# A change to a kernel

A Trainium2 kernel in raw Bass. Each change is traced through the code before it is run; then its result is given, and at the end why.

## The inputs

From the reference program:

~~~python
D_MODEL = 1024
BATCH = 1
SEQ = 128
DEPTH = 1
DEC_BATCH = 1
DEC_SEQ = 512
PAST_LEN = 128
GRID_W = 64
D_RNN = D_MODEL
RNN_HEADS = 16
RNN_BLOCK = D_RNN // RNN_HEADS
RG_CONV_W = 4
RG_C = 8.0
D_CONV = D_MODEL
CONV_K = 31
N_EXPERTS = 16
EC_CAPACITY = 2
D_FF_E = 2 * D_MODEL
D_IN = D_RNN + 2 * D_CONV + 2 * D_MODEL
EPS = 1e-6
kernel_name = 'hybrid_rglru_conformer_ecmoe_diffusion_step'
_drawn_inputs = setup_inputs
def setup_inputs(seed: int = 0) -> dict:
    key = jax.random.key(seed)
    ks = jax.random.split(key, 32)
    f32 = jnp.float32
    nrm = lambda k, shape, s: jax.random.normal(k, shape, f32) * s
    u = jax.random.uniform(ks[12], (DEPTH, 2, D_RNN), f32, minval=0.9, maxval=0.999)
    a0 = u ** (1.0 / RG_C)
    lam = jnp.log(a0) - jnp.log1p(-a0)
    return {
        'x_prompt': nrm(ks[0], (BATCH, SEQ, D_MODEL), 1.0),
        'x_sample': nrm(ks[1], (DEC_BATCH, DEC_SEQ, D_MODEL), 1.0),
        'state_rglru': nrm(ks[2], (DEC_BATCH, DEPTH, 2, D_RNN), 0.5),
        'c': nrm(ks[3], (DEC_BATCH, D_MODEL), 1.0),
        'c_ctx': nrm(ks[4], (D_MODEL,), 1.0),
        'norm1_g': 1.0 + nrm(ks[5], (DEPTH, D_MODEL), 0.02),
        'norm2_g': 1.0 + nrm(ks[6], (DEPTH, D_MODEL), 0.02),
        'w_mod': nrm(ks[7], (DEPTH, D_MODEL, 6 * D_MODEL), 0.5 * D_MODEL ** -0.5),
        'b_mod': nrm(ks[8], (DEPTH, 6 * D_MODEL), 0.01),
        'w_in': nrm(ks[9], (DEPTH, D_MODEL, D_IN), D_MODEL ** -0.5),
        'rnn_conv_w': nrm(ks[10], (DEPTH, RG_CONV_W, D_RNN), RG_CONV_W ** -0.5),
        'rnn_conv_b': nrm(ks[11], (DEPTH, D_RNN), 0.01),
        'rnn_gate_w': nrm(ks[13], (DEPTH, 2, 2, RNN_HEADS, RNN_BLOCK, RNN_BLOCK), RNN_BLOCK ** -0.5),
        'rnn_gate_b': nrm(ks[14], (DEPTH, 2, 2, D_RNN), 0.01),
        'rnn_lambda': lam,
        'w_rnn_out': nrm(ks[15], (DEPTH, D_RNN, D_MODEL), D_RNN ** -0.5),
        'conv_dw_w': nrm(ks[16], (DEPTH, CONV_K, D_CONV), CONV_K ** -0.5),
        'conv_dw_b': nrm(ks[17], (DEPTH, D_CONV), 0.01),
        'conv_ln_g': 1.0 + nrm(ks[18], (DEPTH, D_CONV), 0.02),
        'conv_ln_b': nrm(ks[19], (DEPTH, D_CONV), 0.01),
        'w_conv_out': nrm(ks[20], (DEPTH, D_CONV, D_MODEL), D_CONV ** -0.5),
        'w_out': nrm(ks[21], (DEPTH, D_MODEL, D_MODEL), D_MODEL ** -0.5),
        'w_router': nrm(ks[22], (DEPTH, D_MODEL, N_EXPERTS), D_MODEL ** -0.5),
        'w_e1': nrm(ks[23], (DEPTH, N_EXPERTS, D_MODEL, D_FF_E), D_MODEL ** -0.5),
        'w_e3': nrm(ks[24], (DEPTH, N_EXPERTS, D_MODEL, D_FF_E), D_MODEL ** -0.5),
        'w_e2': nrm(ks[25], (DEPTH, N_EXPERTS, D_FF_E, D_MODEL), D_FF_E ** -0.5),
        'final_norm_g': 1.0 + nrm(ks[26], (D_MODEL,), 0.02),
    }
def setup_inputs(seed=0):
    import zlib
    import numpy as np
    out = dict(_drawn_inputs(seed))
    spreads = {}
    factors = {'norm1_g': 5.482,
     'norm2_g': 8.0,
     'rnn_gate_b': 8.0,
     'conv_dw_b': 8.0,
     'conv_ln_g': 8.0,
     'conv_ln_b': 8.0,
     'final_norm_g': 2.781}
    for name, (base, spread) in spreads.items():
        noise = np.random.default_rng([zlib.crc32(name.encode()), seed]).standard_normal(out[name].shape)
        drawn = base * np.exp(spread * noise) if base else spread * noise
        out[name] = __import__('jax').numpy.asarray(drawn.astype(out[name].dtype))
    for name, factor in factors.items():
        out[name] = (out[name] * factor).astype(out[name].dtype)
    return out
~~~

## The kernel

This version passes the check below. Parts that the changes do not touch are left out, as marked.

~~~python
from contextlib import ExitStack
import concourse.bass as bass
from concourse import mybir
P = 128
D = 1024
KD = D // P
NP, NS = 128, 512
N = NP + NS
NT = N // P
HALF = N // 2
GRID_W = 64
GRID_H = NS // GRID_W
TAPS4 = 4
TAPS31 = 31
MID = TAPS31 // 2
E = 16
FF = 2 * D
KF = FF // P
CAP_P = 2 * NP // E
CAP_S = 2 * NS // E
CAP = CAP_S + CAP_P
# ... lines 22 to 27 stand in the diff
ALU = mybir.AluOpType
ACT = mybir.ActivationFunctionType
AX = mybir.AxisListType
F32 = mybir.dt.float32
F32R = mybir.dt.float32r
U32 = mybir.dt.uint32
C_BMOD, C_N1, C_N2, C_LNG, C_LNB, C_TAB = 0, 48, 56, 64, 72, 80
G_STATE, G_RCB, G_CDB, G_RCW, G_GB, G_LAM, G_CDW, G_NLAM = 0, 2, 3, 4, 8, 12, 14, 45
NG = 47
NCOLS = C_TAB + 8 * NG
SLOT = 4096
NSLOT = 6
# ... lines 40 to 43 left out
class Steps:
    def __init__(self, eng, sem):
        self.eng, self.sem, self.n = eng, sem, 0
    def did(self, ins):
        ins.then_inc(self.sem, 1)
        self.n += 1
    def wait(self, back=0):
        if self.n > back:
            self.eng.wait_ge(self.sem, self.n - back)
    def restart(self):
        self.wait()
# ... lines 55 to 70 left out
def trunk_layer(nc, a):
# ... lines 72 to 85 left out
    xn_dram = nc.dram_tensor("xn_dram", [N, D], F32, kind="Internal").ap()
    acc_dram = nc.dram_tensor("acc_dram", [N, D], F32, kind="Internal").ap()
    with ExitStack() as ctx:
        place = {}
        def sb(name, shape, dt=F32):
            place[name] = -(-nc.sbuf_base // 32) * 32
            return ctx.enter_context(nc.sbuf_tensor(name, shape, dt))
        def rounded(name, under, at, *shape):
            return nc.alloc_sbuf_tensor_at(name, [P, *shape], F32R, offset=place[under] + 4 * at)
        def sem(name):
            return ctx.enter_context(nc.semaphore(name))
        ring = sb("ring", [P, NSLOT * SLOT])
        uT = sb("uT", [P, KD, N])
        xr = sb("xr", [P, NT, D])
# ... lines 100 to 103 left out
        gw = sb("gw", [P, 2, 4, P])
        cols = sb("cols", [P, NCOLS])
        cur = sb("cur", [P, NG, 2])
        cur_taps = sb("cur_taps", [P, G_RCW + 1 - G_RCB, 2])
        modc = sb("modc", [P, 48, 2])
        a1 = sb("a1", [P, KD, 2])
        a2 = sb("a2", [P, KD, 2])
        ident = sb("ident", [P, P])
        ones = sb("ones", [P, P])
        vecs = sb("vecs", [P, 4, P])
        c_rows = sb("c_rows", [2 * KD, P])
        mod_tiles = sb("mod_tiles", [4 * 16, P])
        silu_c = sb("silu_c", [P, KD, 4])
        silu_parts = sb("silu_parts", [P, KD, 4], F32R)
        sp = sb("sp", [P, 5, 16])
        ln_sq = sb("ln_sq", [P, 2, N])
        last = sb("last", [P, 2, KD])
        last_t = sb("last_t", [16, P])
        wr = sb("wr", [P, KD, E])
# ... lines 123 to 132 stand in the diff
        idx_s = sb("idx_s", [CAP, 1], U32)
        ps = ctx.enter_context(nc.psum_tensor("ps", [P, 8, 512], F32))
        turned_merged = ps[:, 5:7, :].rearrange("p b c -> p (b c)")[:, 0:N]
        def flat(t):
            return t[:, :, :].rearrange("p a b -> p (a b)")
        ya_f, cu_f = flat(ya), flat(cu)
        def slot(s, n=1):
            return ring[:, s * SLOT:(s + n) * SLOT]
        def temps(at, *shape):
# ... lines 142 to 144 left out
            v = ring[:, TEMPS + at:TEMPS + at + n]
# ... lines 146 to 150 left out
        at = 0
        lr_r = temps(at, 2, 2, LX)
        lr_i = temps(at + 4 * LX, 2, 2, LX)
        lr_a = temps(at + 8 * LX, 2, 2, LX)
        lr_q = temps(at + 12 * LX, 2, 2, LX)
        at = 16 * LX
        glu = temps(at, 2, N)
# ... lines 158 to 167 stand in the diff
        u_hi = rounded("u_hi", "xr", 0, KD, N)
        u_lo = rounded("u_lo", "uT", 0, KD, N)
        m_lo = rounded("m_lo", "uT", 0, KD, N)
        a_lo = rounded("a_lo", "ring", WA_OFF, 3, KD, 256)
        a_hi = [rounded(f"a_hi{n}", "ring", c, KD, 256) for n, c in enumerate((6 * D, 22 * D))]
        ya_lo = rounded("ya_lo", "ya", 0, KD, N)
        yb_lo = rounded("yb_lo", "cu", 0, KD, N)
        xn2 = ring[:, at + 2 * NT * D:at + 3 * NT * D].rearrange("p (t d) -> p t d", t=NT)
        b_raw = ring[:, 2 * D:6 * D].rearrange("p (n k c) -> p n k c", n=4, k=2)
        b_lo = rounded("b_lo", "ring", 2 * D, 4, 2, 512)
        b_hi = [rounded(f"b_hi{n}", "ring", c, 2, 512) for n, c in enumerate((0, D, 6 * D, 7 * D))]
# ... lines 179 to 181 left out
        mod_lo = rounded("mod_lo", "ring", 0, 4, 2, 2 * D)
        mod_hi = rounded("mod_hi", "ring", 4 * SLOT, 2, 2, 2 * D)
# ... lines 184 to 190 left out
        xe = ya_f[0:CAP, D:2 * D]
# ... lines 192 to 205 left out
        wr_loaded = sem("wr_loaded")
# ... lines 207 to 238 left out
        gate_done = sem("gate_done")
# ... lines 240 to 286 left out
        x2_ready = sem("x2_ready")
        ssq2_ready = sem("ssq2_ready")
        ms2_ready = sem("ms2_ready")
        root2_ready = sem("root2_ready")
        r2_ready = sem("r2_ready")
        xn2_ready = sem("xn2_ready")
        rows_stored = sem("rows_stored")
        vt_turned = sem("vt_turned")
# ... lines 295 to 302 stand in the diff
        soft_turned = sem("soft_turned")
        top_ready = sem("top_ready")
        top_turned = sem("top_turned")
        idx_ready = sem("idx_ready")
        w_loaded = [sem(f"w_loaded{s}") for s in range(NSLOT)]
        unit_hi = sem("unit_hi")
        unit_split = sem("unit_split")
# ... lines 310 to 314 left out
        xe_loaded = sem("xe_loaded")
# ... lines 316 to 361 left out
        def _(eng):
# ... lines 363 to 369 left out
            def load_a(i, kind):
                eng.dma_start(wa(kind), w_in[:, :, bass.ds(i * 256 + kind * D, 256)]).then_inc(wa_loaded[kind], 16)
# ... lines 372 to 379 left out
            for t in range(NT):
                eng.dma_start(xr[:, t, :], x_prompt if t == 0 else x_sample[t - 1]).then_inc(x_loaded, 16)
            eng.dma_start(wr[:, :, :], w_router).then_inc(wr_loaded, 16)
# ... lines 383 to 389 left out
            with eng.Fori(0, 3) as i:
# ... lines 391 to 393 left out
                eng.wait_ge(gate_done, i * 8 + 8)
# ... lines 395 to 398 left out
            for q in range(36):
# ... lines 400 to 404 left out
                if q == 20:
# ... lines 406 to 413 left out
                    eng.dma_start(bias2, a["b_mod"][0:1, 5 * D:6 * D].broadcast_to([CAP, D])).then_inc(slot_rows_loaded, 16)
                for t in {32: (0,), 33: (1,), 34: (2,), 35: (3, 4)}.get(q, ()):
                    eng.dma_start(xr[:, t, :], x_prompt if t == 0 else x_sample[t - 1]).then_inc(x_reloaded, 16)
# ... lines 417 to 421 left out
            for part in range(2):
                eng.dma_start(g1b[:, part, :], mod_rows[part:part + 1, 2 * D:3 * D].broadcast_to([P, D])).then_inc(rows_loaded, 16)
            eng.dma_start(bias1, a["b_mod"][0:1, 2 * D:3 * D].broadcast_to([P, D])).then_inc(rows_loaded, 16)
# ... lines 425 to 435 left out
            eng.wait_ge(vt_turned, NT)
            eng.wait_ge(rows_stored, 16 * 2 * NT)
            load_chunk(0, 4)
            load_chunk(0, 5)
            eng.dma_start(gf, a["final_norm_g"].rearrange("(o d) -> o d", o=1).broadcast_to([P, D])).then_inc(gf_loaded, 16)
# ... lines 441 to 454 left out
            eng.wait_ge(scattered, 16 * E)
            for t in range(NT):
                eng.dma_start(xr[:, t, :], acc_dram[P * t:P * t + P, :]).then_inc(fin_loaded[t], 16)
            for t in range(NT):
                eng.wait_ge(out_ready, t + 1)
                eng.dma_start(a["y_prompt"][0] if t == 0 else a["y_sample"][0].rearrange("(t p) d -> t p d", p=P)[t - 1],
                              xr[:, t, :]).then_inc(out_stored, 16)
# ... lines 462 to 464 left out
        def _(eng):
# ... lines 466 to 468 left out
            step.wait()
# ... lines 470 to 473 left out
            eng.memset(gw[:, :, :, :], 0.0).then_inc(consts_ready, 1)
            def vec_in(rows, tile, src):
                n = src.shape[0]
                eng.dma_start(vecs[rows:rows + n, tile, :], src).then_inc(vec_loaded, 16)
# ... lines 478 to 495 left out
                eng.dma_start(mod_rows[:, i * (2 * D):(i + 1) * (2 * D)], mod_row).then_inc(mod_row_stored, 16)
            with eng.Fori(0, 4) as i:
                for n in range(4):
                    t, d = n // 2, n % 2
                    eng.wait_ge(gate_sig, i * 8 + (2 * n + 2))
                    eng.wait_ge(xc_ready, i * 2 + (t + 1))
                    eng.tensor_tensor(lr_i[:, t, d, :], lr_i[:, t, d, :], xc[:, t, :], ALU.mult).then_inc(ix_ready, 1)
# ... lines 503 to 508 stand in the diff
                eng.indirect_dma_start(out=xe, out_offset=None, in_=xn_dram,
                                       in_offset=bass.IndirectOffsetOnAxis(ap=idx_g[:, 0:1], axis=0))\
# ... lines 511 to 517 stand in the diff
                eng.wait_ge(xe_loaded, i * 16 + 16)
                gather(i + 1)
                step.did(eng.tensor_copy(idx_s[:, :], idx_t[:, bass.ds(i, 1)]))
                step.wait()
                eng.wait_ge(ye_ready, i + 1)
                eng.indirect_dma_start(out=acc_dram, out_offset=bass.IndirectOffsetOnAxis(ap=idx_s[:, 0:1], axis=0),
                                       in_=ye, in_offset=None, compute_op=ALU.add).then_inc(scattered, 16)
# ... lines 525 to 527 left out
        def _(eng):
            for at, c in ((0, a["c_ctx"]), (KD, a["c"][0])):
                eng.dma_start(c_rows[at:at + KD, :], c.rearrange("(r p) -> r p", p=P)).then_inc(c_loaded, 16)
# ... lines 531 to 534 left out
            step.wait()
            eng.activation(silu_parts[:, :, 0:2].rearrange("p k s -> p s k"), silu_c[:, :, 0:2].rearrange("p k s -> p s k"), ACT.Copy).then_inc(silu_ready, 1)
# ... lines 537 to 543 left out
            def mod_sums(i):
# ... lines 545 to 549 left out
                eng.activation(mod_row.rearrange("s (b c) -> s b c", b=4), ps[0:4, b:b + 4, :], ACT.Copy).then_inc(mod_row_ready, 1)
# ... lines 551 to 555 left out
            for t in range(NT):
                if t:
                    eng.wait_ge(ssq_ready, t)
                eng.activation(xn1[:, t, :], xr[:, t, :], ACT.Square, accum_out=rstat[:, 0, t:t + 1]).then_inc(ssq_ready, 1)
            eng.wait_ge(ms_ready, 1)
            eng.activation(rstat[:, 2, :], rstat[:, 1, :], ACT.Sqrt).then_inc(root_ready, 1)
# ... lines 562 to 564 left out
            for t in range(NT):
                eng.activation(xn1[:, t, :], xr[:, t, :], ACT.Copy, scale=rstat[:, 3, t:t + 1]).then_inc(xn1_ready, 1)
            mod_high(6)
            def ut_part(k):
                eng.wait_ge(xt_turned, k + 1)
                eng.activation(uT[:, k, 0:NP], ps[:, 2 * (k % 2) + 1, 0:NP], ACT.Identity,
                               scale=a1[:, k, 0:1], bias=modc[:, k, 0:1]).then_inc(ut_prompt, 1)
# ... lines 572 to 581 left out
            for h in range(2):
                eng.activation(u_hi[:, 4 * h:4 * h + 4, :], uT[:, 4 * h:4 * h + 4, :], ACT.Copy).then_inc(u_hi_ready, 1)
# ... lines 584 to 586 left out
            step.wait()
            eng.activation(sp[:, 1, :], sp[:, 0, :], ACT.Exp, scale=-1.0).then_inc(exp_lam_ready, 1)
# ... lines 589 to 591 left out
            def a_high(i, kind, first=False):
# ... lines 593 to 597 left out
                eng.activation(a_hi[kind % 2][:, :, :], wa(kind), ACT.Copy).then_inc(a_hi_ready, 1)
# ... lines 599 to 606 left out
            def piece_high(q):
# ... lines 608 to 612 left out
                eng.activation(b_hi[q % 4][:, :, :], b_raw[:, q % 4, :, :], ACT.Copy).then_inc(piece_hi, 1)
# ... lines 614 to 621 left out
            def first_tap(i):
                eng.wait_ge(taps_ready, i + 1)
                eng.wait_ge(xr_copied, i * 2 + 2)
                for t in range(2):
                    eng.activation(xc[:, t, :], xpad[:, t, 0:LX], ACT.Identity, scale=cur_taps[:, G_RCW - G_RCB, t:t + 1],
                                   bias=cur_taps[:, 0, t:t + 1]).then_inc(tap0_ready, 1)
            def act_channels(i, final):
# ... lines 629 to 639 left out
                for n in range(8):
# ... lines 641 to 643 left out
                    eng.wait_ge(gate_done, i * 8 + (n + 1))
                    eng.activation(dst, ps[:, b:b + 2, 0:LX // 2], ACT.Sigmoid,
                                   bias=cur[:, G_GB + 2 * d + g, t:t + 1]).then_inc(gate_sig, 1)
                eng.wait_ge(gate_sig, i * 8 + 8)
                for n in range(4):
# ... lines 649 to 651 left out
                    step.wait(1)
# ... lines 653 to 682 left out
            def yb_high(k0, k1):
                for k in range(k0, k1):
                    eng.wait_ge(ln_scaled, k + 1)
                    for out in (y_hi, cu):
                        ins = eng.activation(out[:, k, :], cu[:, k, :], ACT.Silu, scale=cols[:, C_LNG + k:C_LNG + k + 1],
                                             bias=cols[:, C_LNB + k:C_LNB + k + 1])
# ... lines 689 to 692 left out
            for h in range(2):
                eng.activation(y_hi[:, 4 * h:4 * h + 4, :], ya[:, 4 * h:4 * h + 4, :], ACT.Copy).then_inc(y_hi_ready, 1)
# ... lines 695 to 721 left out
            def merged_high(k):
                eng.wait_ge(mt_turned, k + 1)
                eng.activation(m_hi[:, k, :], turned_merged, ACT.Copy).then_inc(mt_hi_ready, 1)
            for k in range(4):
                merged_high(k)
                piece_high(32 + k)
            merged_high(4)
            piece_high(36)
            merged_high(5)
            merged_high(6)
            piece_high(37)
# ... lines 733 to 767 stand in the diff
                    if free is not None:
                        eng.wait_ge(unit_used, units(*free, half))
                    eng.activation(w_hi[m % 2][:, 2 * half:2 * half + 2, :], chunk(m)[:, 2 * half:2 * half + 2, :],
                                   ACT.Copy).then_inc(unit_hi, 1)
            def hi_xe(n):
                eng.wait_ge(xe_modulated, n)
                eng.activation(xe_hi[:, :, :], xeT[:, :, :], ACT.Copy).then_inc(xe_hi_ready, 1)
# ... lines 775 to 778 left out
            def hi_h(i, half):
                eng.wait_ge(h_turned, i * 2 + (half + 1))
                eng.activation(h_hi[:, 8 * half:8 * half + 8, :].rearrange("p (b k) c -> p b (k c)", b=2),
                               ps[:, 6:8, 0:4 * CAP], ACT.Copy).then_inc(h_hi_ready, 1)
# ... lines 783 to 797 left out
            eng.wait_ge(rows_stored, 16 * 2 * NT)
# ... lines 799 to 805 left out
            for t in range(NT + 1):
                if t < NT:
# ... lines 808 to 810 left out
                    eng.activation(xn1[:, t % 2, :], xr[:, t, :], ACT.Square, accum_out=rstat[:, 0, t:t + 1]).then_inc(fin_ssq, 1)
                if t:
                    eng.wait_ge(fin_ms, t)
                    eng.activation(rstat[:, 2, t - 1:t], rstat[:, 1, t - 1:t], ACT.Sqrt).then_inc(fin_root, 1)
        @block.vector
        def _(eng):
            step = Steps(eng, dve_step)
            def inverse_root(ssq_sem, n, ms_sem, root_sem, t0, t1):
                eng.wait_ge(ssq_sem, n)
                eng.tensor_scalar(rstat[:, 1, t0:t1], rstat[:, 0, t0:t1], 1.0 / D, EPS, ALU.mult, ALU.add).then_inc(ms_sem, 1)
            def mod_low(n):
                for half in range(2):
                    eng.wait_ge(mod_hi_ready, n + half + 1)
                    eng.tensor_tensor(mod_lo[:, n % 4, half, :], slot(n % 4)[:, 2 * D * half:2 * D * half + 2 * D],
                                      mod_hi[:, n // 2 % 2, half, :].bitcast(F32), ALU.subtract).then_inc(mod_split, 1)
            def mod_columns(i):
# ... lines 827 to 830 left out
                step.wait()
# ... lines 832 to 842 left out
            eng.tensor_tensor(silu_parts[:, :, 2:4].rearrange("p k s -> p s k"), silu_c[:, :, 0:2].rearrange("p k s -> p s k"),
                              silu_parts[:, :, 0:2].bitcast(F32).rearrange("p k s -> p s k"), ALU.subtract).then_inc(silu_split, 1)
# ... lines 845 to 850 left out
            eng.reciprocal(rstat[:, 3, :], rstat[:, 2, :]).then_inc(r_ready, 1)
# ... lines 852 to 864 left out
            for h in range(2):
                eng.wait_ge(u_hi_ready, h + 1)
                eng.tensor_tensor(u_lo[:, 4 * h:4 * h + 4, :], uT[:, 4 * h:4 * h + 4, :], u_hi[:, 4 * h:4 * h + 4, :].bitcast(F32),
                                  ALU.subtract).then_inc(u_split, 1)
# ... lines 869 to 873 left out
            step.wait()
            step.did(eng.reciprocal(poly, s2))
            step.wait()
# ... lines 877 to 917 left out
            def dve_channels(i, final):
# ... lines 919 to 959 left out
                for n in range(4):
                    t, d = n // 2, n % 2
                    eng.wait_ge(decay_sq, i * 4 + (n + 1))
                    eng.scalar_tensor_tensor(out=lr_q[:, t, d, :], in0=lr_q[:, t, d, :], scalar=1.0, in1=lr_r[:, t, d, :],
                                             op0=ALU.add, op1=ALU.mult).then_inc(in_sq, 1)
# ... lines 965 to 971 left out
                step.wait()
# ... lines 973 to 981 left out
                step.wait()
# ... lines 983 to 988 left out
                eng.tensor_copy(last[:, 1, bass.ds(i * 2, 2)], lr_r[:, :, 1, 0]).then_inc(lru_done, 1)
# ... lines 990 to 996 left out
            def centre(k0, k1):
                for k in range(k0, k1):
                    eng.tensor_tensor(cu[:, k, :], cu[:, k, :], ln_mu, ALU.add).then_inc(ln_centred, 1)
            def yb_low(k0, k1):
                for k in range(k0, k1):
                    eng.wait_ge(yb_hi_ready, k + 1)
                    eng.tensor_tensor(yb_lo[:, k, :], cu[:, k, :], y_hi[:, k, :].bitcast(F32), ALU.subtract).then_inc(yb_split, 1)
            def merge_tiles(g):
                order = MERGES.index(g)
                rows = gate_rows2 if g == 3 else gate_rows
                for t in range(NT):
# ... lines 1008 to 1011 left out
                    if g < 4:
                        eng.tensor_tensor(m, rows[t], ps[:, tile_bank(n), :], ALU.mult).then_inc(m_ready, 1)
                    else:
                        step.did(eng.tensor_tensor(rows[t], rows[t], ps[:, tile_bank(n), :], ALU.mult))
                        step.wait()
                        eng.tensor_tensor(m, m, rows[t], ALU.add).then_inc(m_ready, 1)
            piece_low(7)
            for h in range(2):
                eng.wait_ge(y_hi_ready, h + 1)
                eng.tensor_tensor(ya_lo[:, 4 * h:4 * h + 4, :], ya[:, 4 * h:4 * h + 4, :], y_hi[:, 4 * h:4 * h + 4, :].bitcast(F32),
                                  ALU.subtract).then_inc(y_split, 1)
# ... lines 1023 to 1028 left out
            step.wait()
# ... lines 1030 to 1043 left out
            for g in range(3, 7):
# ... lines 1045 to 1047 left out
                if g == 3:
                    step.wait()
                    for k in range(KD):
                        eng.tensor_tensor(cu[:, k, :], cu[:, k, :], ln_rs, ALU.mult).then_inc(ln_scaled, 1)
# ... lines 1052 to 1058 left out
            def merged_low(k):
                eng.wait_ge(mt_hi_ready, k + 1)
                eng.tensor_tensor(m_lo[:, k, :], turned_merged, m_hi[:, k, :].bitcast(F32), ALU.subtract).then_inc(mt_split, 1)
            for k in range(4):
# ... lines 1063 to 1065 left out
                piece_low(32 + k)
                if k == 0:
                    eng.wait_ge(slot_rows_loaded, 16 * 7)
                    step.did(eng.tensor_tensor(g2b, g2b, g2b_lo, ALU.add))
                    step.wait()
                    eng.tensor_tensor(g2b, g2b, bias2, ALU.add).then_inc(rows_ready, 1)
                    for table, column in ((xe_scale, a2), (xe_shift, modc[:, 24:24 + KD, :])):
# ... lines 1073 to 1078 stand in the diff
            merged_low(6)
            piece_low(37)
            merged_low(7)
            eng.wait_ge(rows_loaded, 16 * 3)
            step.did(eng.tensor_tensor(g1b, g1b, g1b_lo, ALU.add))
            step.wait()
            for s in range(2):
                step.did(eng.tensor_tensor(g1b[:, s, :], g1b[:, s, :], bias1, ALU.add))
            piece_low(38)
            def residual(h, t):
                n = NT * (8 + h) + t
                eng.wait_ge(tile_done, n + 1)
                b = 5 + t % 2 if h else tile_bank(n)
                x = xr[:, t, 512 * h:512 * h + 512]
# ... lines 1093 to 1158 stand in the diff
                step.did(eng.tensor_tensor(xeT.rearrange("p (b k) c -> p b (k c)", b=2), ps[:, 0:2, 0:half * CAP],
                                           xe_scale.rearrange("p (b k) c -> p b (k c)", b=2), ALU.mult))
                step.wait()
                eng.tensor_tensor(xeT[:, :, :], xeT[:, :, :], xe_shift, ALU.add).then_inc(xe_modulated, 1)
            def split_piece(i, m):
                for half in range(2):
                    w = chunk(m)[:, 2 * half:2 * half + 2, :]
                    eng.wait_ge(unit_hi, units(i, m, half))
                    eng.tensor_tensor(w_lo(m)[:, 2 * half:2 * half + 2, :], w,
                                      w_hi[m % 2][:, 2 * half:2 * half + 2, :].bitcast(F32), ALU.subtract)\
                        .then_inc(unit_split, 1)
            def split_xe(n):
                eng.wait_ge(xe_hi_ready, n)
                eng.tensor_tensor(xe_lo[:, :, :], xeT[:, :, :], xe_hi[:, :, :].bitcast(F32), ALU.subtract).then_inc(xeT_ready, 1)
            def hidden(i, half):
# ... lines 1174 to 1176 left out
                eng.tensor_tensor(v, v, ps[0:CAP, 2:4, :], ALU.mult).then_inc(h_ready, 1)
            def split_h(i, half):
                eng.wait_ge(h_hi_ready, i * 2 + (half + 1))
                hi, lo = (x[:, 8 * half:8 * half + 8, :].rearrange("p (b k) c -> p b (k c)", b=2) for x in (h_hi, h_lo))
                eng.tensor_tensor(lo, ps[:, 6:8, 0:4 * CAP], hi.bitcast(F32), ALU.subtract).then_inc(hT_ready, 1)
# ... lines 1182 to 1215 left out
            for t in range(NT + 1):
                if t < NT:
                    inverse_root(fin_ssq, t + 1, fin_ms, fin_root, t, t + 1)
                if t:
# ... lines 1220 to 1222 left out
                    step.wait()
                    eng.scalar_tensor_tensor(out=xr[:, n, :], in0=xr[:, n, :], scalar=rstat[:, 3, n:t], in1=gf,
                                             op0=ALU.mult, op1=ALU.mult).then_inc(out_ready, 1)
        @block.tensor
        def _(eng):
            eng.wait_ge(consts_ready, 4)
            eng.wait_ge(c_loaded, 32)
            eng.transpose(ps[:, 7, 0:2 * KD], c_rows[:, :], ident[0:2 * KD, 0:2 * KD]).then_inc(c_turned, 1)
# ... lines 1231 to 1245 left out
            def mod_turn(i):
                eng.wait_ge(mod_tiled, 16 * i + 16)
                eng.transpose(ps[:, 4 * (i % 2), 0:64], mod_tiles[:, :], ident[0:64, 0:64]).then_inc(mod_turned, 1)
# ... lines 1249 to 1261 left out
            first = C_TAB + 8 * G_RCW
# ... lines 1263 to 1285 left out
            with eng.Fori(0, 4) as i:
# ... lines 1287 to 1301 left out
                for n in range(8):
# ... lines 1303 to 1313 left out
                    ins.then_inc(gate_done, 1)
# ... lines 1315 to 1348 left out
            eng.transpose(ps[0:16, 7, 0:P], flat(last), ident[:, :]).then_inc(last_turned, 1)
# ... lines 1350 to 1376 left out
            for k in range(KD):
# ... lines 1378 to 1383 left out
                    parts = ((m_hi, b_hi[k // 2][:, k % 2, :]), (m_hi, b_lo[:, k // 2, k % 2, :]), (m_lo, b_hi[k // 2][:, k % 2, :]))
                    for n, (x, w) in enumerate(parts):
                        ins = eng.matmul(ps[:, tile_bank(NT * 8 + t), :], x[:, k, P * t:P * t + P], w,
                                         start=k == 0 and n == 0, stop=k == KD - 1 and n == 2)
                    if k == KD - 1:
                        ins.then_inc(tile_done, 1)
                if k in (1, 3, 5):
# ... lines 1391 to 1396 stand in the diff
                for k in range(KD):
                    if t == 0 and k % 2 == 0:
                        eng.wait_ge(piece_split, 37 + k // 2)
                    for n, (x, w) in enumerate(((m_hi, b_hi[k // 2][:, k % 2, :]), (m_hi, b_lo[:, k // 2, k % 2, :]),
# ... lines 1401 to 1450 stand in the diff
                    ins = eng.transpose(ps[:, k // 4, CAP * (k % 4):CAP * (k % 4) + CAP], xe[:, P * k:P * k + P],
                                        ident[0:CAP, 0:CAP])
                ins.then_inc(xe_turned, 1)
            def turn_h(half):
                for k in range(8):
                    ins = eng.transpose(ps[:, 6 + k // 4, CAP * (k % 4):CAP * (k % 4) + CAP],
                                        hs[:, (8 * half + k) * P:(8 * half + k + 1) * P], ident[0:CAP, 0:CAP])
                ins.then_inc(h_turned, 1)
            eng.wait_ge(idx_ready, 3)
            turn_xe(1)
            with eng.Fori(0, E) as i:
                eng.wait_ge(xeT_ready, i + 1)
                def rows_times(m, bank, x_hi, x_lo, k0, first, last_one):
# ... lines 1464 to 1513 left out
~~~

## The check

Each version is built for the chip and then run in the instruction-level simulator with its race detector on. The run must end, and the outputs must be finite and agree with the reference within bounds. A version can fail by a data race, a semaphore race, a deadlock, NaN or inf, wrong values, a read of memory that it has not written, or a refusal by the build. The simulator fills memory that was never written with NaN and refuses most reads of bytes that still belong to an earlier tile.

## Change 1, to the kernel above

~~~diff
--- before.py
+++ after.py
@@ -22,6 +22,7 @@
 DIN = 5 * D
 EPS = 1e-6
 RG_C = 8.0
+R_LATE, R_PROMPT = 32, 64
 S0 = NP + 3
 LX = 644
 LXP = LX + TAPS4
@@ -123,10 +124,14 @@
         rstat = sb("rstat", [P, 4, NT])
         soft = sb("soft", [P, NT, E])
         sstat = sb("sstat", [P, 3, NT])
-        lg = sb("lg", [E, N])
-        idx = sb("idx", [E, CAP], U32)
-        idx_f = sb("idx_f", [E, CAP])
-        gates_e = sb("gates_e", [E, CAP])
+        wrs = sb("wrs", [P, KD, 2, E])
+        logit_shift = sb("logit_shift", [P, 2, E])
+        lg = sb("lg", [R_PROMPT + E, NS // 2])
+        best = sb("best", [R_PROMPT + E, CAP_S])
+        idx = sb("idx", [R_PROMPT + E, CAP_S], U32)
+        idx_off = sb("idx_off", [96, 1])
+        pick = sb("pick", [CAP_S, 2, E])
+        idx_f = sb("idx_f", [CAP_S, E])
         idx_t = sb("idx_t", [CAP, E + 1], U32)
         gate_t = sb("gate_t", [CAP, E])
         idx_g = sb("idx_g", [CAP, 1], U32)
@@ -158,10 +163,13 @@
         cv = temps(at + 2 * N, 2, N)
         xc = temps(at + 4 * N, 2, LX)
         ln_mu = gw[:, :, :, :].rearrange("p a b c -> p (a b c)")[:, 0:N]
+        gw_rest = gw[:, :, :, :].rearrange("p a b c -> p (a b c)")[:, N:2 * 4 * P]
+        soft_groups = gw_rest[:, 0:192].rearrange("p (h g e) -> p h g e", h=2, g=3)
+        packed = gw_rest[0:R_PROMPT + E, 192:192 + 2 * CAP].rearrange("p (a c) -> p a c", a=2)
         ln_rs = ring[:, 2 * SLOT:2 * SLOT + N]
         at = 2 * SLOT + D
         merged = ring[:, at:at + NT * D].rearrange("p (t d) -> p t d", t=NT)
-        vT = ring[:, at:at + N * KD].rearrange("p (k c) -> p k c", k=KD)
+        x2T = ring[:, at:at + N * KD].rearrange("p (k c) -> p k c", k=KD)
         gate_rows2 = [ring[:, at + NT * D + 512 * t:at + NT * D + 512 * (t + 1)] for t in range(NT)]
         m_hi = rounded("m_hi", "ring", at + NT * D, KD, N)
         y_hi = rounded("y_hi", "ring", at + 2 * NT * D, KD, N)
@@ -295,8 +303,13 @@
         vt_dve = sem("vt_dve")
         vt_act = sem("vt_act")
         logit_done = sem("logit_done")
-        lg_ready = sem("lg_ready")
-        lg_turned = sem("lg_turned")
+        wrs_ready = sem("wrs_ready")
+        logit_read = sem("logit_read")
+        shift_done = sem("shift_done")
+        shift_ready = sem("shift_ready")
+        groups_cleared = sem("groups_cleared")
+        best_ready = sem("best_ready")
+        best_packed = sem("best_packed")
         max_ready = sem("max_ready")
         exp_ready = sem("exp_ready")
         soft_ready = sem("soft_ready")
@@ -503,6 +516,18 @@
                 for t in range(2):
                     eng.wait_ge(conv_done, i * 2 + (t + 1))
                     eng.tensor_copy(cu[:, bass.ds(i * 2 + t, 1), :], cv[:, t:t + 1, :]).then_inc(cv_copied, 1)
+            eng.wait_ge(gate_done, 4 * 8)
+            eng.memset(packed, 0.0).then_inc(groups_cleared, 1)
+            eng.wait_ge(groups_cleared, 1)
+            eng.memset(idx_off[0:R_LATE, :], float(NP)).then_inc(groups_cleared, 1)
+            eng.wait_ge(groups_cleared, 2)
+            eng.memset(idx_off[R_LATE:R_PROMPT, :], float(NP + NS // 2)).then_inc(groups_cleared, 1)
+            eng.wait_ge(groups_cleared, 3)
+            eng.memset(idx_off[R_PROMPT:96, :], 0.0).then_inc(groups_cleared, 1)
+            eng.wait_ge(groups_cleared, 4)
+            eng.memset(soft_groups[:, :, 0:2, :], 0.0).then_inc(groups_cleared, 1)
+            eng.wait_ge(groups_cleared, 5)
+            eng.memset(soft_groups[:, :, 2, :], -1.0).then_inc(groups_cleared, 1)
             def gather(col):
                 step.did(eng.tensor_copy(idx_g[:, :], idx_t[:, bass.ds(col, 1)]))
                 step.wait()
@@ -511,7 +536,8 @@
                     .then_inc(xe_loaded, 16)
             eng.wait_ge(idx_ready, 3)
             eng.wait_ge(rows_stored, 16 * 2 * NT)
-            gather(0)
+            eng.indirect_dma_start(out=xe, out_offset=None, in_=xn_dram,
+                                   in_offset=bass.IndirectOffsetOnAxis(ap=idx_t[:, 0:1], axis=0)).then_inc(xe_loaded, 16)
             step.restart()
             with eng.Fori(0, E) as i:
                 eng.wait_ge(xe_turned, i + 1)
@@ -733,35 +759,44 @@
             merged_high(7)
             piece_high(38)
             piece_high(39)
-            def norm_rows(t):
+            def norm_root(t):
                 eng.wait_ge(x2_ready, NT + t + 1)
-                if t:
-                    eng.wait_ge(xn2_ready, t)
                 eng.activation(xn2[:, t, :], xr[:, t, :], ACT.Square, accum_out=rstat[:, 0, t:t + 1]).then_inc(ssq2_ready, 1)
+                if t == NT - 1:
+                    copy_half(t)
                 eng.wait_ge(ms2_ready, t + 1)
                 eng.activation(rstat[:, 2, t:t + 1], rstat[:, 1, t:t + 1], ACT.Sqrt).then_inc(root2_ready, 1)
+            def norm_rows(t):
                 eng.wait_ge(r2_ready, t + 1)
                 eng.activation(xn2[:, t, :], xr[:, t, :], ACT.Copy, scale=rstat[:, 3, t:t + 1]).then_inc(xn2_ready, 1)
+                eng.dma_start(acc_dram[P * t:P * t + P, :], xr[:, t, :]).then_inc(rows_stored, 16)
                 eng.wait_ge(xn2_ready, t + 1)
                 eng.dma_start(xn_dram[P * t:P * t + P, :], xn2[:, t, :]).then_inc(rows_stored, 16)
-                eng.dma_start(acc_dram[P * t:P * t + P, :], xr[:, t, :]).then_inc(rows_stored, 16)
-            def modulate_half(t):
+            def copy_half(t):
                 eng.wait_ge(vt_turned, t + 1)
-                for k in range(4, KD):
-                    ins = eng.activation(vT[:, k, P * t:P * t + P], ps[:, 2 * (t % 2) + 1, P * (k - 4):P * (k - 3)], ACT.Identity,
-                                         scale=a2[:, k, min(t, 1):min(t, 1) + 1], bias=modc[:, 24 + k, min(t, 1):min(t, 1) + 1])
-                ins.then_inc(vt_act, 1)
-            for t in range(NT - 1):
+                eng.activation(x2T[:, 4:KD, P * t:P * t + P], ps[:, 2 * (t % 2) + 1, :].rearrange("p (k c) -> p k c", k=4),
+                               ACT.Copy).then_inc(vt_act, 1)
+            for t in range(2):
+                norm_root(t)
                 norm_rows(t)
-                if t:
-                    modulate_half(t - 1)
-            modulate_half(NT - 2)
-            norm_rows(NT - 1)
-            modulate_half(NT - 1)
-            for t in range(NT):
-                eng.wait_ge(max_ready, 1)
-                eng.activation(soft[:, t, :], ps[:, 5, 16 * t:16 * t + 16], ACT.Exp, bias=sstat[:, 0, t:t + 1],
-                               accum_out=sstat[:, 1, t:t + 1]).then_inc(exp_ready, 1)
+            copy_half(0)
+            copy_half(1)
+            norm_root(2)
+            norm_rows(2)
+            copy_half(2)
+            norm_root(3)
+            norm_rows(3)
+            copy_half(3)
+            norm_root(4)
+            eng.wait_ge(max_ready, 1)
+            eng.activation(soft[:, :, :], soft[:, :, :], ACT.Exp).then_inc(exp_ready, 1)
+            norm_rows(4)
+            eng.wait_ge(groups_cleared, 6)
+            eng.wait_ge(best_ready, 1)
+            eng.activation(packed[0:E, 1, 0:CAP_S], best[0:E, :], ACT.Copy).then_inc(best_packed, 1)
+            eng.activation(packed[R_LATE:R_LATE + E, 1, 0:CAP_S][:, ::-1], best[R_LATE:R_LATE + E, :], ACT.Copy).then_inc(best_packed, 1)
+            eng.activation(packed[R_PROMPT:R_PROMPT + E, 1, CAP_S:CAP], best[R_PROMPT:R_PROMPT + E, 0:CAP_P], ACT.Copy)\
+                .then_inc(best_packed, 1)
             def hi_piece(i, m, free):
                 eng.wait_ge(w_loaded[MOE_SLOTS[m % NSLOT]], i * 32 + 16 * (m // NSLOT + 1))
                 for half in range(2):
@@ -1073,6 +1108,10 @@
                         for s, lo, hi in ((1, 0, CAP_S), (0, CAP_S, CAP)):
                             ins = eng.tensor_copy(table[:, :, lo:hi], column[:, :, s:s + 1].broadcast_to([P, KD, hi - lo]))
                     ins.then_inc(xe_tables, 1)
+                    eng.wait_ge(wr_loaded, 16)
+                    for s in range(2):
+                        eng.tensor_tensor(wrs[:, :, s, :], wr[:, :, :], a2[:, :, s:s + 1].broadcast_to([P, KD, E]), ALU.mult)\
+                            .then_inc(wrs_ready, 1)
             merged_low(4)
             piece_low(36)
             merged_low(5)
@@ -1093,66 +1132,110 @@
                 step.did(eng.tensor_tensor(prod[:, n % 2, :], ps[:, b, :], g1b[:, min(t, 1), 512 * h:512 * h + 512], ALU.mult))
                 step.wait()
                 eng.tensor_tensor(x, x, prod[:, n % 2, :], ALU.add).then_inc(x2_ready, 1)
-            def modulate_half(t):
+            def copy_half(t):
                 eng.wait_ge(vt_turned, t + 1)
-                for k in range(4):
-                    ins = eng.tensor_scalar(vT[:, k, P * t:P * t + P], ps[:, 2 * (t % 2), P * k:P * k + P],
-                                            a2[:, k, min(t, 1):min(t, 1) + 1], modc[:, 24 + k, min(t, 1):min(t, 1) + 1],
-                                            ALU.mult, ALU.add)
-                ins.then_inc(vt_dve, 1)
+                eng.tensor_copy(x2T[:, 0:4, P * t:P * t + P], ps[:, 2 * (t % 2), :].rearrange("p (k c) -> p k c", k=4))\
+                    .then_inc(vt_dve, 1)
+            def mean_square(t):
+                inverse_root(ssq2_ready, t + 1, ms2_ready, root2_ready, t, t + 1)
+            def row_scale(t):
+                eng.wait_ge(root2_ready, t + 1)
+                eng.reciprocal(rstat[:, 3, t:t + 1], rstat[:, 2, t:t + 1]).then_inc(r2_ready, 1)
             def logits(t):
                 eng.wait_ge(logit_done, t + 1)
-                eng.tensor_copy(lg[:, P * t:P * t + P], ps[0:E, 4, P * (t % 4):P * (t % 4) + P]).then_inc(lg_ready, 1)
+                eng.wait_ge(r2_ready, t + 1)
+                eng.scalar_tensor_tensor(out=soft[:, t, :], in0=ps[:, (4, 7)[t % 2], 0:E], scalar=rstat[:, 3, t:t + 1],
+                                         in1=logit_shift[:, min(t, 1), :], op0=ALU.mult, op1=ALU.add).then_inc(logit_read, 1)
             eng.wait_ge(x_reloaded, 16 * NT)
             step.wait()
             for t in range(NT):
                 if t == 3:
                     piece_low(39)
                 residual(0, t)
-            for t in range(NT):
+            eng.wait_ge(shift_done, 1)
+            eng.tensor_copy(logit_shift.rearrange("p s e -> p (s e)"), ps[:, 3, 0:2 * E]).then_inc(shift_ready, 1)
+            for t in range(2):
                 residual(1, t)
-                inverse_root(ssq2_ready, t + 1, ms2_ready, root2_ready, t, t + 1)
-                eng.wait_ge(root2_ready, t + 1)
-                eng.reciprocal(rstat[:, 3, t:t + 1], rstat[:, 2, t:t + 1]).then_inc(r2_ready, 1)
-                if t:
-                    modulate_half(t - 1)
-                if t >= 2:
-                    logits(t - 2)
-            modulate_half(NT - 1)
-            logits(NT - 2)
-            logits(NT - 1)
-            eng.wait_ge(lg_turned, 1)
-            step.did(eng.tensor_reduce(sstat[:, 2, :], ps[:, 5, 0:16 * NT].rearrange("p (t e) -> p t e", e=E), AX.X, ALU.max))
-            step.wait()
-            eng.tensor_scalar(sstat[:, 0, :], sstat[:, 2, :], -1.0, None, ALU.mult).then_inc(max_ready, 1)
-            eng.wait_ge(exp_ready, NT)
+                mean_square(t)
+                row_scale(t)
+            eng.wait_ge(shift_ready, 1)
+            copy_half(0)
+            copy_half(1)
+            residual(1, 2)
+            mean_square(2)
+            row_scale(2)
+            logits(0)
+            logits(1)
+            copy_half(2)
+            residual(1, 3)
+            mean_square(3)
+            row_scale(3)
+            logits(2)
+            copy_half(3)
+            residual(1, 4)
+            logits(3)
+            copy_half(4)
+            mean_square(4)
+            row_scale(4)
+            logits(4)
+            eng.wait_ge(logit_read, NT)
+            step.did(eng.tensor_reduce(sstat[:, 0, :], soft[:, :, :], AX.X, ALU.max))
+            step.wait()
+            eng.tensor_tensor(soft[:, :, :], soft[:, :, :], sstat[:, 0, :].rearrange("p (t o) -> p t o", o=1).broadcast_to([P, NT, E]),
+                              ALU.subtract).then_inc(max_ready, 1)
+            eng.wait_ge(exp_ready, 1)
+            step.did(eng.tensor_reduce(sstat[:, 1, :], soft[:, :, :], AX.X, ALU.add))
+            step.wait()
             step.did(eng.reciprocal(sstat[:, 2, :], sstat[:, 1, :]))
             step.wait()
-            for t in range(NT):
-                eng.tensor_scalar(soft[:, t, :], soft[:, t, :], sstat[:, 2, t:t + 1], None, ALU.mult).then_inc(soft_ready, 1)
-            eng.wait_ge(soft_turned, NT)
-            step.did(eng.tensor_copy(lg[:, 0:NP], ps[0:E, 6, 0:NP]))
-            step.did(eng.tensor_copy(lg[:, NP:N], ps[0:E, 7, :]))
-            step.wait()
-            for rows, first, rounds in ((lg[:, NP:N], 0, CAP_S // 8), (lg[:, 0:NP], CAP_S, CAP_P // 8)):
-                for r in range(rounds):
-                    best = gates_e[:, first + 8 * r:first + 8 * r + 8]
-                    step.did(eng.max(best, rows))
+            eng.wait_ge(groups_cleared, 6)
+            scale = sstat[:, 2, :].rearrange("p (t o) -> p t o", o=1).broadcast_to([P, NT, E])
+            for g in range(2):
+                eng.tensor_tensor(soft_groups[:, :, g, 0:E], soft[:, 1 + 2 * g:3 + 2 * g, :], scale[:, 1 + 2 * g:3 + 2 * g, :], ALU.mult)\
+                    .then_inc(soft_ready, 1)
+            eng.tensor_tensor(soft_groups[:, 0, 2, 0:E], soft[:, 0, :], scale[:, 0, :], ALU.mult).then_inc(soft_ready, 1)
+            eng.wait_ge(soft_turned, 1)
+            step.did(eng.tensor_copy(lg[:, :], ps[0:R_PROMPT + E, 6, 0:NS // 2]))
+            step.wait()
+            for r in range(CAP_S // 8):
+                eight = best[:, 8 * r:8 * r + 8]
+                ins = eng.max(eight, lg[:, :])
+                if r < CAP_S // 8 - 1:
+                    step.did(ins)
                     step.wait()
-                    step.did(eng.max_index(idx[:, first + 8 * r:first + 8 * r + 8], best, rows))
-                    if r < rounds - 1:
-                        step.wait()
-                        step.did(eng.match_replace(rows, best, rows, -1.0))
-                        step.wait()
-            step.wait()
-            step.did(eng.tensor_scalar(idx_f[:, 0:CAP_S], idx[:, 0:CAP_S], float(NP), None, ALU.add))
-            eng.tensor_copy(idx_f[:, CAP_S:CAP], idx[:, CAP_S:CAP]).then_inc(top_ready, 1)
+                else:
+                    ins.then_inc(best_ready, 1)
+                    eng.wait_ge(best_ready, 1)
+                step.did(eng.max_index(idx[:, 8 * r:8 * r + 8], eight, lg[:, :]))
+                if r < CAP_S // 8 - 1:
+                    step.wait()
+                    step.did(eng.match_replace(lg[:, :], eight, lg[:, :], -1.0))
+                    step.wait()
+            step.wait()
+            for first, last_row, out, n in ((0, E, packed[0:E, 0, 0:CAP_S], CAP_S),
+                                            (R_LATE, R_LATE + E, packed[R_LATE:R_LATE + E, 0, 0:CAP_S][:, ::-1], CAP_S),
+                                            (R_PROMPT, R_PROMPT + E, packed[R_PROMPT:R_PROMPT + E, 0, CAP_S:CAP], CAP_P)):
+                eng.tensor_scalar(out, idx[first:last_row, 0:n], idx_off[first:last_row, :], None, ALU.add).then_inc(top_ready, 1)
             eng.wait_ge(top_turned, 1)
-            eng.tensor_copy(idx_t[:, 0:E], ps[0:CAP, 0, 0:E]).then_inc(idx_ready, 1)
-            eng.tensor_copy(idx_t[:, E:E + 1], ps[0:CAP, 0, E - 1:E]).then_inc(idx_ready, 1)
-            eng.tensor_copy(gate_t[:, :], ps[0:CAP, 0, E:2 * E]).then_inc(idx_ready, 1)
+            i_early, i_late = (ps[0:CAP_S, 0, c:c + E] for c in (0, R_LATE))
+            v_early, v_late = (ps[0:CAP_S, 0, CAP + c:CAP + c + E] for c in (0, R_LATE))
+            step.did(eng.tensor_copy(idx_t[CAP_S:CAP, 0:E], ps[CAP_S:CAP, 0, R_PROMPT:R_PROMPT + E]))
+            step.did(eng.tensor_copy(pick[:, 1, :], i_late))
+            step.did(eng.tensor_copy(gate_t[0:CAP_S, :], v_late))
+            step.wait()
+            step.did(eng.tensor_tensor(pick[:, 0, :], v_early, gate_t[0:CAP_S, :], ALU.is_ge))
+            step.did(eng.tensor_tensor(idx_f[:, :], i_early, pick[:, 1, :], ALU.subtract))
+            step.wait()
+            step.did(eng.tensor_tensor(idx_f[:, :], idx_f[:, :], pick[:, 0, :], ALU.mult))
+            step.wait()
+            eng.tensor_tensor(idx_t[0:CAP_S, 0:E], idx_f[:, :], pick[:, 1, :], ALU.add).then_inc(idx_ready, 1)
+            eng.wait_ge(idx_ready, 1)
+            step.did(eng.tensor_tensor(gate_t[0:CAP_S, :], v_early, gate_t[0:CAP_S, :], ALU.max))
+            eng.tensor_copy(gate_t[CAP_S:CAP, :], ps[CAP_S:CAP, 0, CAP + R_PROMPT:CAP + R_PROMPT + E]).then_inc(idx_ready, 1)
+            eng.tensor_copy(idx_t[:, E:E + 1], idx_t[:, E - 1:E]).then_inc(idx_ready, 1)
             eng.wait_ge(idx_ready, 3)
             eng.wait_ge(rows_ready, 1)
+            step.wait()
             def modulate_xe(n):
                 eng.wait_ge(xe_turned, n)
                 half = KD // 2
@@ -1391,6 +1474,17 @@
                     ins.then_inc(piece_used, 1)
                 if 1 <= k <= 4:
                     turn_merged(k + 3)
+            def turn_rows(t):
+                eng.wait_ge(x2_ready, NT + t + 1)
+                if t == 1:
+                    eng.wait_ge(shift_ready, 1)
+                if t >= 2:
+                    eng.wait_ge(vt_dve, t - 1)
+                    eng.wait_ge(vt_act, t - 1)
+                for k in range(KD):
+                    ins = eng.transpose(ps[:, 2 * (t % 2) + k // 4, P * (k % 4):P * (k % 4) + P], xr[:, t, P * k:P * k + P],
+                                        ident[:, :])
+                ins.then_inc(vt_turned, 1)
             def last_products(t):
                 if t >= 2:
                     eng.wait_ge(x2_ready, NT + t - 1)
@@ -1401,50 +1495,47 @@
                                                 (m_lo, b_hi[k // 2][:, k % 2, :]))):
                         ins = eng.matmul(ps[:, 5 + t % 2, :], x[:, k, P * t:P * t + P], w,
                                          start=k == 0 and n == 0, stop=k == KD - 1 and n == 2)
+                    if t >= 2 and k == 3:
+                        turn_rows(t - 1)
                 ins.then_inc(tile_done, 1)
-            def turn_normed(t):
-                eng.wait_ge(xn2_ready, t + 1)
-                if t >= 2:
-                    eng.wait_ge(vt_dve, t - 1)
-                    eng.wait_ge(vt_act, t - 1)
-                for k in range(KD):
-                    ins = eng.transpose(ps[:, 2 * (t % 2) + k // 4, P * (k % 4):P * (k % 4) + P], xn2[:, t, P * k:P * k + P],
-                                        ident[:, :])
-                ins.then_inc(vt_turned, 1)
             def router(t):
                 eng.wait_ge(vt_dve, t + 1)
                 eng.wait_ge(vt_act, t + 1)
-                if t >= 1:
-                    eng.wait_ge(lg_ready, t)
+                if t >= 2:
+                    eng.wait_ge(logit_read, t - 1)
                 for k in range(KD):
-                    ins = eng.matmul(ps[0:E, 4, P * (t % 4):P * (t % 4) + P], wr[:, k, :], vT[:, k, P * t:P * t + P],
+                    ins = eng.matmul(ps[:, (4, 7)[t % 2], 0:E], x2T[:, k, P * t:P * t + P], wrs[:, k, min(t, 1), :],
                                      start=k == 0, stop=k == KD - 1)
                 ins.then_inc(logit_done, 1)
             eng.wait_ge(wr_loaded, 16)
-            for t in range(NT):
-                last_products(t)
-                if t == 2:
-                    eng.wait_ge(x2_ready, NT)
-                if t >= 2:
-                    turn_normed(t - 2)
-                if t >= 3:
-                    router(t - 3)
-            turn_normed(3)
+            eng.wait_ge(wrs_ready, 2)
+            for s in range(2):
+                for k in range(KD):
+                    ins = eng.matmul(ps[:, 3, E * s:E * s + E], modc[:, 24 + k, s:s + 1].broadcast_to([P, P]), wr[:, k, :],
+                                     start=k == 0, stop=k == KD - 1)
+            ins.then_inc(shift_done, 1)
+            last_products(0)
+            last_products(1)
+            eng.wait_ge(x2_ready, NT)
+            turn_rows(0)
+            last_products(2)
+            router(0)
+            last_products(3)
+            router(1)
+            last_products(4)
             router(2)
-            turn_normed(4)
             router(3)
+            turn_rows(4)
             router(4)
-            for t in range(NT):
-                eng.wait_ge(lg_ready, t + 1)
-                ins = eng.transpose(ps[:, 5, 16 * t:16 * t + 16], lg[:, P * t:P * t + P], ident[0:E, 0:E])
-            ins.then_inc(lg_turned, 1)
-            for t in range(NT):
-                eng.wait_ge(soft_ready, t + 1)
-                b, c = (6, 0) if t == 0 else (7, P * (t - 1))
-                eng.transpose(ps[0:E, b, c:c + P], soft[:, t, :], ident[:, :]).then_inc(soft_turned, 1)
-            eng.wait_ge(top_ready, 1)
-            eng.transpose(ps[0:CAP, 0, 0:E], idx_f[:, :], ident[0:E, 0:E])
-            eng.transpose(ps[0:CAP, 0, E:2 * E], gates_e[:, :], ident[0:E, 0:E]).then_inc(top_turned, 1)
+            eng.wait_ge(soft_ready, 3)
+            for h in range(2):
+                ins = eng.transpose(ps[0:R_PROMPT + E, 6, P * h:P * h + P],
+                                    soft_groups[:, h, :, :].rearrange("p g e -> p (g e)")[:, 0:R_PROMPT + E], ident[:, :])
+            ins.then_inc(soft_turned, 1)
+            eng.wait_ge(top_ready, 3)
+            eng.transpose(ps[0:CAP, 0, 0:CAP], packed[:, 0, :], ident[0:CAP, 0:CAP])
+            eng.wait_ge(best_packed, 3)
+            eng.transpose(ps[0:CAP, 0, CAP:2 * CAP], packed[:, 1, :], ident[0:CAP, 0:CAP]).then_inc(top_turned, 1)
             def turn_xe(n):
                 eng.wait_ge(xe_loaded, n * 16)
                 for k in range(KD):
~~~

### Trace

1. Hunks in order.
- Constants `R_LATE, R_PROMPT = 32, 64`.
- SBUF: new `wrs`, `logit_shift`, `best`, `idx_off`, `pick`; `lg` [80,256], `idx` [80,64], `idx_f` [64,16].
- Views `soft_groups`, `packed` inside `gw` columns 640..1024; `vT` renamed `x2T`.
- Semaphores: two removed, seven added.
- GpSimd: six memsets; first gather indexes `idx_t[:, 0:1]`.
- ScalarE: `norm_root`, `norm_rows`, `copy_half`, one Exp, three `packed` copies.
- VectorE: `wrs`; logits, softmax, top-k, merge of two halves.
- TensorE: `turn_rows`, new `router` (banks 4/7), shift matmuls (bank 3), transposes into banks 6 and 0.

2. Do the `gw` views fit? `gw_rest` has 1024 − 640 = 384 columns; `soft_groups` takes 0..192, `packed` 192..352. `ln_mu` stops at column 640. The memsets follow `wait_ge(gate_done, 4 * 8)`, the last of 32 gate increments. The lines that load and read `gw` are left out.

3. Do the two shift groups in bank 3 disturb each other? Group s=0 fills columns 0:16 and finishes before s=1 starts on 16:32. The Trainium skill, page "PSUM — Partial Sum Buffer", states that a first matmul clears the written-bits of the bank and leaves the data. Columns 0:16 are only read afterwards, so both sums survive.

4. Is bank 3 free when the shift matmuls write it? Their only waits are `wr_loaded` 16 and `wrs_ready` 2, the latter raised at k == 0 of VectorE's `merged_low` loop. Just before them on TensorE stand matmuls into `tile_bank(NT * 8 + t)` for t = 0..4, read later by `residual(0, t)`. That is five live banks, and `turned_merged` holds banks 5 and 6. The passing code waits `x2_ready, NT` before transposing into banks 0..3, while `last_products(0)` and `(1)` write banks 5 and 6 before that wait. This leaves five of the six banks 0, 1, 2, 3, 4, 7. The shift matmuls come before `wait_ge(x2_ready, NT)`. If one tile's bank is 3, the shift overwrites columns 0:32 of that tile before `residual(0, t)` reads them, with nothing ordering TensorE against VectorE. The definition of `tile_bank` is left out, so the printed lines neither confirm nor close this.

5. Later uses of bank 3: `turn_rows(1)` writes banks 2, 3 after `wait_ge(shift_ready, 1)`, raised by the copy into `logit_shift`. Closed by that line.

6. Does the schedule run through? TensorE order: LP0, LP1, TR0, LP2 (TR1 inside), R0, LP3 (TR2), R1, LP4 (TR3), R2, R3, TR4, R4.
- TR1 needs `x2_ready` 7: `residual(1,1)` needs only LP1.
- R0 needs `vt_dve` 1 and `vt_act` 1; both `copy_half(0)` need only TR0.
- LP3 needs `x2_ready` 7; TR2 needs 8, from `residual(1,2)` after LP2.
- VectorE `logits(1)` needs R1, which follows LP3, which needs nothing later than `residual(1,2)`.
- LP4 needs `x2_ready` 8; TR3 needs 9 and `vt_*` 2. `residual(1,3)` follows `copy_half(2)` (TR2 done) and LP3.
- R2 needs `logit_read` 1; R3 needs 2 and `vt_*` 4. VectorE `logits(2)`, `copy_half(3)` and ScalarE `copy_half(3)` need R2 and TR3.
- TR4 needs `x2_ready` 10; `residual(1,4)` needs LP4. ScalarE `norm_root(4)` holds `copy_half(4)` before `ms2_ready` 5; VectorE runs `logits(3)`, `copy_half(4)`, `mean_square(4)`. Both need only TR4 and `ssq2_ready` 5.
No cycle appears.

7. Bank sharing between engines. VectorE copies from banks 0/2, ScalarE from 1/3; TR(t) waits both `vt_*` t−1, covering tile t−2. `router(t)` reuses bank 4 or 7 after `logit_read` t−1, and R0 follows `x2_ready` 5. Transposes into bank 6 wait `soft_ready` 3, which descends from `x2_ready` 10. Bank 0 is rewritten after `top_ready` 3, which descends from R4 and thus `vt_dve` 5. `turn_xe(1)` writes banks 0, 1 after `idx_ready` 3. The `ALU.max` reading `v_early` increments only `step`, but it precedes the two copies that raise `idx_ready` on VectorE's strict-FIFO queue.

8. Removed wait `xn2_ready, t`. Square of tile t writes `xn2[:, t]` and `rstat[:, 0, t]`, disjoint from tile t−1. The Copy over the same `xn2[:, t]` waits `r2_ready` t+1, which descends from `ssq2_ready` t+1. The `acc_dram` store follows `x2_ready` NT+t+1 on the same queue. `rows_stored` still totals 160.

9. `x2T` aliases `merged`, as `vT` did; its writes wait `vt_turned`, which descends from `x2_ready` 6 and so from the products of `m_hi`. `wrs` is written before `wrs_ready` 2, `logit_shift` before `shift_ready` 1, which VectorE itself awaits. `soft`: `logit_read` 5, reduce, `max_ready`, `exp_ready` chain every access.

10. Unwritten bytes? `soft_groups` is fully set (groups 0, 1 to 0, group 2 to −1). Its first 80 columns transpose into rows 0..79 × 256, exactly `lg`. `packed` is zeroed on 80 partitions; `idx_off` on 0..96, starts 0, 32, 64. `idx_t[0:64]`, `[64:80]` and column 16 are written before `idx_ready` 3; the `[64:80]` copy is covered by `step.wait()`.

11. Values. Row e, column 128h+p of group g is tile 1+2g+h, token 128+256g+column: offsets 128 and 384 match `float(NP)` and `NP + NS // 2`. Prompt rows hold 128 real values and 128 of −1, offset 0; only the first 16 picks are used. Early descending against late reversed, the pairwise maximum gives the top 64 of 512. Index = (early − late)·pick + late, integers below 2^24. `is_ge` reads `gate_t` before the `max` rewrites it, ordered by `step.wait()`. Logits: r·(x2·(a2⊙wr)) + shift·wr equals the old (xn2⊙a2 + shift)·wr, since r is per token.

12. Operand legality. Each VectorE instruction has at most one PSUM tensor input; starts 0, 32, 64 match between inputs. Three forms: reversed outputs `[:, ::-1]` on ScalarE and VectorE, a zero-step stationary operand `broadcast_to([P, P])`, and an index operand with row pitch 17. "VectorE: DVE Perf Modes" names step ±1 for VectorE; for the other cases the Trainium skill does not say, so they remain open risks. The `best` reads on ScalarE wait `best_ready`, raised by the last round's `max`, which follows the seven earlier rounds through `step.wait()`.

13. Weighing. No deadlock, unwritten read or arithmetic fault follows from the printed lines. The riskiest access is the shift matmul into bank 3; bank 3's later reuse is closed by `wait_ge(shift_ready, 1)`, but no printed wait orders the write itself against `residual(0, t)`. It is harmless only if bank 3 is the one spare bank among six. The bank choices throughout the change are consistent elsewhere, and `residual(0, ·)` precedes the shift read in a way that fits a spare bank. The printed lines prove no fault, so the forecast is a pass, with a race on bank 3 as the first alternative and a build refusal second.

Verdict before the run: it passes the check (chance of passing: 60 in 100).

### Result

The version passed the check. It also gave the right result on a Trainium2 chip.

## Why change 1 passed

A near version failed with a data race:

~~~text
RaceCondition: Serialization hazard (Pool instruction with Q7 core 2 writing SBUF partitions 32-47 then Pool instruction with Q7 core 0 writing SBUF partitions 32-47): the earlier instruction is Pool instruction #56 and engine Pool is only synchronized with Pool instructions through #48 when the current instruction issues; two Q7 cores both reading, or both writing, the same 16 SBUF partitions at the same time can corrupt data and hang the Pool engine (seen on trn2 hardware). Make the Pool engine wait for the earlier instruction's completion before it issues the current one.
Earlier instruction:
[cut]
~~~

From that version to this one (the hunks that bear on the fault; 4 others are left out):

~~~diff
--- before.py
+++ after.py
@@ -518,8 +519,13 @@
             eng.wait_ge(gate_done, 4 * 8)
             eng.memset(packed, 0.0).then_inc(groups_cleared, 1)
+            eng.wait_ge(groups_cleared, 1)
             eng.memset(idx_off[0:R_LATE, :], float(NP)).then_inc(groups_cleared, 1)
+            eng.wait_ge(groups_cleared, 2)
             eng.memset(idx_off[R_LATE:R_PROMPT, :], float(NP + NS // 2)).then_inc(groups_cleared, 1)
+            eng.wait_ge(groups_cleared, 3)
             eng.memset(idx_off[R_PROMPT:96, :], 0.0).then_inc(groups_cleared, 1)
+            eng.wait_ge(groups_cleared, 4)
             eng.memset(soft_groups[:, :, 0:2, :], 0.0).then_inc(groups_cleared, 1)
+            eng.wait_ge(groups_cleared, 5)
             eng.memset(soft_groups[:, :, 2, :], -1.0).then_inc(groups_cleared, 1)
             def gather(col):
~~~

The weakest new place is the run of six GpSimd memsets. `packed` covers partitions 0..79; `idx_off[0:R_LATE]`, `[R_LATE:R_PROMPT]` and `[R_PROMPT:96]` start at 0, 32 and 64.

The rule comes from the message: two Q7 cores writing the same 16 partitions at once is a hazard on trn2, even for different tensors, unless the Pool engine first waits for the earlier instruction's completion. Cores count from the operand's start partition. In the `packed` memset (start 0) core 2 writes partitions 32-47; in the `idx_off[R_LATE:R_PROMPT]` memset (start 32) core 0 writes them. The text of both instructions is cut, so this pair is likely, not named. The Trainium skill, page "GPSIMD Engine Reference", agrees on the cause: consecutive Pool instructions are no barrier between cores.

In the near version the memsets followed one another with no wait, and the run failed there. In the passing version each memset after the first stands behind `eng.wait_ge(groups_cleared, 1)` up to `eng.wait_ge(groups_cleared, 5)`, each met only by the completion of the memset before it. The first of these already separates the likely pair; it also separates `packed` from `idx_off[R_PROMPT:96]`. `eng.wait_ge(groups_cleared, 4)` keeps the `soft_groups` memsets (start 0) behind the `idx_off` memsets that start at 32 and 64. The passing version also gave the right result on a chip.

The trace in hindsight. No single step decided it; steps 6, 7, 10 and 11 closed deadlock, banks, unwritten bytes and values. The real risk was missed: steps 2 and 10 treat the memsets only for size, coverage and `gate_done`, never their order among Q7 cores nor the `groups_cleared` waits between them. Step 2 rested on left-out `gw` lines; steps 4 and 13 on the left-out `tile_bank`, with the spare bank a guess. The run settles that doubt: no race was reported on bank 3. It also settles step 12 (the build accepted the reversed outputs, zero-step operand and `idx_t[:, 0:1]`).

To carry over. When a raw Bass change adds consecutive GpSimd instructions that write overlapping partition ranges from different start partitions, count the Q7 cores from each start and check that a completion wait stands between them, even when the tensors differ.
